# Two-layer block: gated FFNs, differential and sparse attention, state-space branch

A Trainium2 kernel in raw Bass, and a series of changes to it. Each change is traced through the code, then its result is given.

A loop of two layers runs on all five engine queues at once, with semaphores whose thresholds carry a per-layer stride such as `L * 16`. The sync engine streams weights into `raw_a` and `raw_b`; the scalar engine rounds them into `hi` copies, the vector engine subtracts to get `lo` copies, and `mm3` sums three products per matmul. Each layer runs a gated FFN, a normalisation, the input projection, attention with the state-space scan, the output projection, a second normalisation, a gate and a second FFN. The eight PSUM banks are shared by many steps, so every rewrite of a bank by the tensor engine has to be ordered after that bank's last reader. Most semaphores are posted on the producing instruction or on a drain.

## The inputs

The reference program's inputs, by name, type and shape:

~~~text
x: float32 [1, 256, 1024]
p: float32 [2, 1, 256, 256]
rel_bias: float32 [32, 8]
ffn1_w_gate: float32 [2, 1024, 2816]
ffn1_w_up: float32 [2, 1024, 2816]
ffn1_w_down: float32 [2, 2816, 1024]
ln1_g: float32 [2, 1024]
ln1_b: float32 [2, 1024]
w_in: float32 [2, 1024, 2472]
w_o: float32 [2, 1024, 1024]
da_lam_q1: float32 [2, 64]
da_lam_k1: float32 [2, 64]
da_lam_q2: float32 [2, 64]
da_lam_k2: float32 [2, 64]
da_subln_g: float32 [2, 128]
ssm_lam_re: float32 [2, 16, 64]
ssm_lam_im: float32 [2, 16, 64]
ssm_log_dt: float32 [2, 16]
ssm_b_re: float32 [2, 16, 64, 16]
ssm_b_im: float32 [2, 16, 64, 16]
ssm_c_re: float32 [2, 16, 16, 64]
ssm_c_im: float32 [2, 16, 16, 64]
ssm_d: float32 [2, 256]
ssm_w_glu: float32 [2, 256, 256]
ln2_g: float32 [2, 1024]
ln2_b: float32 [2, 1024]
ffn2_w_gate: float32 [2, 1024, 2816]
ffn2_w_up: float32 [2, 1024, 2816]
ffn2_w_down: float32 [2, 2816, 1024]
ple_w_proj: float32 [2, 256, 1024]
ple_w_gate: float32 [2, 1024, 1024]
ln3_g: float32 [2, 1024]
ln3_b: float32 [2, 1024]
~~~

## The kernel

This version passes the check below. Parts that the changes do not touch are left out, as marked.

~~~python
import math
from contextlib import ExitStack
import numpy as np
import concourse.bass as bass
from concourse import mybir
from concourse.alu_op_type import AluOpType as ALU
F32 = mybir.dt.float32
F32R = mybir.dt.float32r
ACT = mybir.ActivationFunctionType
AX = mybir.AxisListType
P = 128
D_MODEL, SEQ, DEPTH = 1024, 256, 2
PLE_DIM, D_FF = 256, 2816
KT = D_MODEL // P
NT = SEQ // P
DA_HEADS, DA_QK, DA_V = 4, 64, 128
SSM_GROUP, SSM_WIDTH, SSM_GROUPS, SSM_STATE = 16, 256, 16, 64
SA_HEADS, SA_DIM = 4, 64
IDX_HEADS, IDX_DIM = 8, 32
TOPK = SEQ // 4
REL_BUCKETS, REL_MAX_DIST = 32, 128
N_ATT = DA_HEADS + SA_HEADS
ALPHA = (2 * DEPTH) ** 0.25
LN_EPS = 1e-5
IN_SIZES = (512, 512, 512, SSM_WIDTH, 256, 64, 64, 256, 32, 8)
IN_COLS = sum(IN_SIZES)
C_Q, C_K, C_V, C_U, C_SQ, C_SK, C_SV, C_IQ, C_IK, C_IW = (sum(IN_SIZES[:i]) for i in range(10))
CHUNK = 256
CHUNKS = D_FF // CHUNK
WIN_GROUPS = 6
WIN_COLS = IN_COLS // WIN_GROUPS
assert CHUNKS * CHUNK == D_FF and WIN_COLS * WIN_GROUPS == IN_COLS and WIN_COLS % 2 == 0
A_FFN1, A_WIN = 0, CHUNKS
A_WO = A_WIN + WIN_GROUPS
A_GATE = A_WO + 2
A_FFN2 = A_GATE + 2
A_GROUPS = A_FFN2 + CHUNKS
B_FFN1, B_PROJ = 0, CHUNKS
B_FFN2 = B_PROJ + 1
B_GROUPS = B_FFN2 + CHUNKS
A_UNITS, B_UNITS = 4, 2
A_ALL, B_ALL = A_GROUPS * A_UNITS, B_GROUPS * B_UNITS
NEG = -1e30
TAKEN = -3e38
STATE_TILES = SSM_GROUPS // 2
UNITS = DA_HEADS * NT
TILE_ORDER = [*range(STATE_TILES // 2, STATE_TILES), *range(STATE_TILES // 2)]
MIX_ROWS = (0, 6, 2, 4)
SA_SCORES, SA_TURN, SA_OUT, SA_SCALE = {1: 1, 5: 0}, {3: 1, 7: 0}, {4: 1, 8: 0}, {5: 1, 9: 0}
BU_LATE, SCAN_LATE, C_LATE = {1: 6, 3: 7}, {0: 4, 2: 5, 4: 6, 6: 7}, {1: 3, 3: 4, 5: 5, 7: 6}
R_DT, R_G1, R_B1, R_G2, R_B2, R_RE, R_IM, R_D, R_SUB, ROWS = 0, 8, 16, 24, 32, 40, 48, 56, 58, 59
Q_G1, Q_B1, Q_G2, Q_B2, Q_MAG, Q_COS, Q_SIN, Q_FRE, Q_FIM, Q_MISC, NQ = range(11)
M_D, M_SUB, M_NLAM = 0, 2, 3
TWO_PI = 2 * math.pi
PI_A = 6.28125
PI_B = float(np.float32(round((TWO_PI - PI_A) * 2 ** 21) / 2 ** 21))
PI_C = float(np.float32(TWO_PI - PI_A - PI_B))
ROUND = 1.5 * 2 ** 23
def lam_init(layer):
    return 0.8 - 0.6 * math.exp(-0.3 * layer)
# ... lines 61 to 68 left out
def build(nc, a):
    ctx = ExitStack()
    with ctx:
        def sb(name, shape, dt=F32):
            return ctx.enter_context(nc.sbuf_tensor(name, shape, dt))
        def sem(name):
            return ctx.enter_context(nc.semaphore(name))
# ... lines 76 to 103 left out
        small = sb("small", [P, 8, 8])
        lams = sb("lams", [P, 2])
        lam_consts = sb("lam_consts", [P, 2, DEPTH])
        stats = sb("stats", [P, NT, 2, 6])
        mv = sb("mv", [P, NT, 2])
        var, rstd = sb("var", [P, NT]), sb("rstd", [P, NT])
        mhalf = sb("mhalf", [P, 8])
        isc = sb("isc", [P, NT, SEQ])
        top8 = sb("top8", [P, NT, 8])
        sel = sb("sel", [P, NT, SEQ])
        wis = sb("wis", [P, NT, IDX_HEADS])
        da_e = sb("da_e", [P, 2, 2, SEQ])
        da_nm = sb("da_nm", [P, 2, 2])
# ... lines 117 to 141 left out
        ps = ctx.enter_context(nc.psum_tensor("ps", [P, 8, 512], F32))
        GU, ACC, TR, MISC = 0, 2, 6, 7
        LN_BANKS = (0, 1, 6, 7)
        a_loaded = [sem(f"a_loaded{i}") for i in range(2)]
        b_loaded = [sem(f"b_loaded{i}") for i in range(2)]
        a_hi, a_lo, a_used = sem("a_hi"), sem("a_lo"), sem("a_used")
        b_hi, b_lo, b_used = sem("b_hi"), sem("b_lo"), sem("b_used")
        names = """x_loaded rows_loaded dtrow_loaded lamv_loaded sel_loaded ssm_loaded glu_loaded p_loaded
            gb_loaded gb_used ident_set causal_set dt_expanded rows_turned prm_out table_turned table_out table_stored
            bias_loaded bias_ready dt_exp sin_in sin_out lam_in lam_exp lp_ready
            x_ready turned lnT_scaled lnT_act actT_hi_ready actT_ready p_turned pT_hi_ready pT_ready
            gate_act h_ready h_turned hT_hi_ready hT_ready ffn_done acc_read var_ready rs_ready z_ready
            twiddles b_ready c_ready bc_turned in_out c_out x_updated
            win_done hp_ready kdup_ready ix_turned ix_out qk_turned qk_out ixs_done ixs_read sel_ready
            bu_done bu_out bu_used derot_ready y_ready prod_ready c_done
            das_done das_read da_max da_exp da_a da_turned da_aT da_o da_o_out ss_scaled rms_ready mix_da
            sas_done sas_read sa_max sa_exp sa_turned sa_aT_ready sa_o mix_sa
            y_full gelu_done glu_done glu_act ssm_out mix_turned mixT_hi wo_done
# ... lines 160 to 162 left out
        def mm3(pe, out, act_hi, act_lo, w_hi, w_lo, first, last):
            pe.matmul(out, act_hi, w_hi, start=first, stop=False)
            pe.matmul(out, act_hi, w_lo, start=False, stop=False)
            return pe.matmul(out, act_lo, w_hi, start=False, stop=last)
        def bc(ap, n):
            return ap.unsqueeze(ap.ndim).broadcast_to([*ap.shape, n])
        def rep(ap, n):
            return ap.unsqueeze(1).broadcast_to([ap.shape[0], n, *ap.shape[1:]])
        @block.sync
        def _(sp):
            def load(dst, src, done):
                return sp.dma_start(dst, src).then_inc(done, 16)
            def load_a(L, n, k, srcs):
                for half in range(2):
                    sp.wait_ge(a_lo, L * A_ALL + n * A_UNITS + (k * A_UNITS + 2 * half + 2))
                    for dst, src in srcs(4 * half):
                        load(dst, src, a_loaded[half])
# ... lines 180 to 183 left out
            def ffn(L, gate, up, down, a0, b0, small_loads=None, following=None):
                def gate_up(n, k, col):
                    def srcs(k0):
                        for i, w in enumerate((gate, up)):
                            yield (raw_a[:, k0:k0 + 4, i * CHUNK:(i + 1) * CHUNK],
                                   w[L, k0 * P:(k0 + 4) * P, bass.ds(col, CHUNK)]
                                   .rearrange("(k p) f -> p k f", p=P))
                    load_a(L, n, k, srcs)
                def down_rows(n, k, col):
                    load_b(L, n, k, lambda half: down[L, bass.ds(col + half * P, P), :])
                gate_up(0, a0, 0)
                if small_loads:
                    small_loads()
                with sp.Fori(0, CHUNKS - 1) as c:
                    col = sp.snap(c * CHUNK)
                    gate_up(c, a0 + 1, col + CHUNK)
                    down_rows(c, b0, col)
                if following:
                    following()
                down_rows(0, b0 + CHUNKS - 1, D_FF - CHUNK)
            def wide(w, L, c0, cols, pairs=(0, 2, 4, 6)):
                def srcs(k0):
                    for k in (k0 + 2, k0):
                        r = pairs[k // 2]
                        yield (raw_a[:, k:k + 2, 0:cols],
                               w[L, r * P:(r + 2) * P, c0:c0 + cols].rearrange("(k p) f -> p k f", p=P))
                return srcs
            def load_norm(L, g, b):
                load(gb[:, 0, :], g[bass.ds(L, 1), :].broadcast_to([P, D_MODEL]), s["gb_loaded"])
                load(gb[:, 1, :], b[bass.ds(L, 1), :].broadcast_to([P, D_MODEL]), s["gb_loaded"])
            load(x[:, :, :], a["x"][0].rearrange("(t p) d -> p t d", p=P), s["x_loaded"])
            with sp.Fori(0, DEPTH) as L:
                def small_loads():
                    load(p_nat[:, :, :], a["p"][L, 0].rearrange("(t p) d -> p t d", p=P), s["p_loaded"])
                    load(dt_row[R_DT:R_DT + 8, :], a["ssm_log_dt"][L].rearrange("(j g) -> j g", g=2), s["dtrow_loaded"])
# ... lines 219 to 225 left out
                        load(lamv[:, i, :], a[name][bass.ds(L, 1), :].broadcast_to([P, DA_QK]), s["lamv_loaded"])
                    for i, name in enumerate(("ssm_b_re", "ssm_b_im")):
                        load(b_nat[:, i, :, :], a[name][L].rearrange("(j g) p c -> (g p) j c", g=2), s["ssm_loaded"])
                    for i, name in enumerate(("ssm_c_re", "ssm_c_im")):
                        load(c_nat[:, i, :, :], a[name][L].rearrange("(t g) c p -> (g c) t p", t=2), s["ssm_loaded"])
                    load(glu[:, :, :], a["ssm_w_glu"][L].rearrange("(t p) c -> p t c", p=P), s["glu_loaded"])
                def load_w_in(i):
                    load_a(L, 0, A_WIN + i, wide(a["w_in"], L, (WIN_GROUPS - 1 - i) * WIN_COLS, WIN_COLS))
                ffn(L, a["ffn1_w_gate"], a["ffn1_w_up"], a["ffn1_w_down"], A_FFN1, B_FFN1, small_loads,
                    lambda: load_w_in(0))
                sp.wait_ge(s["gb_used"], L * 3)
                load_norm(L, a["ln1_g"], a["ln1_b"])
                for i in range(1, WIN_GROUPS):
                    load_w_in(i)
                for i in range(2):
                    load_a(L, 0, A_WO + i, wide(a["w_o"], L, i * 512, 512, MIX_ROWS))
                sp.wait_ge(s["actT_ready"], L * 16 + 12)
                load_norm(L, a["ln2_g"], a["ln2_b"])
                load_b(L, 0, B_PROJ, lambda half: a["ple_w_proj"][L, half * P:(half + 1) * P, :])
                for i in range(2):
# ... lines 246 to 249 left out
            for t in range(NT):
                sp.wait_ge(s["x_ready"], DEPTH * NT + t + 1)
                load(a["out"][0][t * P:(t + 1) * P, :], x[:, t, :], s["stored"])
            sp.wait_ge(s["stored"], NT * 16)
        @block.gpsimd
        def _(pool):
            TT, MUL, ADD, SUB = pool.tensor_tensor, ALU.mult, ALU.add, ALU.subtract
            def load_setup(dst, src, done):
                pool.dma_start(dst, src).then_inc(done, 16)
# ... lines 259 to 278 left out
            pool.wait_ge(s["table_stored"], 16)
            pool.dma_start(bias[:, :, :], a["table_rows"]).then_inc(s["bias_loaded"], 16)
            pool.wait_ge(s["bias_loaded"], 16)
            TT(bias[:, :, :], bias[:, :, :], rep(causal[:, :], N_ATT), ADD)
            pool.drain().then_inc(s["bias_ready"], 1)
            def power(L, k):
                for t in range(NT):
                    pool.wait_ge(s["var_ready"], L * 6 + 2 * k + t + 1)
                    TT(rstd[:, t:t + 1], var[:, t:t + 1], mhalf[:, 0:1], ALU.pow).then_inc(s["rs_ready"], 1)
            def update_x(L, k):
                pool.wait_ge(s["gb_loaded"], L * 96 + 32 * (k + 1))
                for t in range(NT):
                    pool.wait_ge(s["z_ready"], L * 4 + 2 * k + t + 1)
                    TT(x[:, t, :], z[:, t, :], gb[:, 0, :], MUL)
                pool.drain()
                for t in range(NT):
                    ins = TT(x[:, t, :], x[:, t, :], gb[:, 1, :], ADD)
                pool.drain().then_inc(s["x_updated"], 1)
                pool.sem_inc(s["gb_used"], 1)
# ... lines 298 to 302 left out
            with pool.Fori(0, DEPTH) as L:
                pool.wait_ge(s["lp_ready"], L + 1)
                pool.wait_ge(s["ssm_loaded"], L * 64 + 64)
                fre, fim = bc(lp[:, Q_FRE, :], SSM_GROUP), bc(lp[:, Q_FIM, :], SSM_GROUP)
                pool.wait_ge(s["x_ready"], L * NT + NT)
                for part, (f0, f1, op) in enumerate(((fre, fim, SUB), (fim, fre, ADD))):
                    TT(b_tmp[:, 0, :, :], b_nat[:, 0, :, :], f0, MUL)
# ... lines 310 to 377 left out
        def _(act):
            def hi_unit(L, n, k, p, cols=512):
                act.wait_ge(a_loaded[p // 2], L * (A_GROUPS * 32) + n * 32 + (k + 1) * 32)
                act.wait_ge(a_used, L * A_ALL + n * A_UNITS + (k * A_UNITS + p + 1))
                act.activation(hi_a[:, 2 * p:2 * p + 2, 0:cols], raw_a[:, 2 * p:2 * p + 2, 0:cols], ACT.Copy).then_inc(a_hi, 1)
            def hi_b_unit(L, m, k, u):
                act.wait_ge(b_loaded[u], L * (B_GROUPS * 16) + m * 16 + (k + 1) * 16)
                act.wait_ge(b_used, L * B_ALL + m * B_UNITS + (k * B_UNITS + u + 1))
                act.activation(hi_b[:, u, :], raw_b[:, u, :], ACT.Copy).then_inc(b_hi, 1)
            def evict(bank, dst, turned, count, done, scale=None):
                act.wait_ge(s[turned], count)
                act.activation(dst, bank, ACT.Copy).then_inc(s[done], 1)
# ... lines 390 to 398 left out
            def ffn(L, a0, b0, f, following):
                base = f * CHUNKS
                def hidden(c, k):
                    act.wait_ge(a_used, L * A_ALL + c * A_UNITS + (A_UNITS + (a0 + k) * A_UNITS + A_UNITS))
                    act.wait_ge(s["h_turned"], L * 2 * CHUNKS + c + (base + k))
                    for t in range(NT):
                        act.activation(h[:, t, :], ps[:, GU + t, 0:CHUNK], ACT.Sigmoid).then_inc(s["gate_act"], 1)
                def hidden_hi(c, k, dst=hT_hi[:, :, :]):
                    act.wait_ge(s["h_turned"], L * 2 * CHUNKS + c + (base + k + 1))
                    act.activation(dst.rearrange("p a t -> p (a t)"), ps[:, TR, :],
                                   ACT.Copy).then_inc(s["hT_hi_ready"], 1)
                for p in range(3):
                    hi_unit(L, 0, a0 + 1, p)
                hidden(0, 0)
                if not f:
                    evict(ps[:, ACC, :], pT_hi[:, :, :].rearrange("p a t -> p (a t)"), "p_turned", L + 1, "pT_hi_ready")
                hi_unit(L, 0, a0 + 1, 3)
                for u in range(2):
                    hi_b_unit(L, 0, b0, u)
                if not f:
                    parameters(L)
                with act.Fori(1, CHUNKS - 1) as c:
                    hi_unit(L, c, a0 + 1, 0)
                    hidden_hi(c, -1)
                    hi_unit(L, c, a0 + 1, 1)
                    hi_unit(L, c, a0 + 1, 2)
                    hidden(c, 0)
                    hi_unit(L, c, a0 + 1, 3)
                    for u in range(2):
                        hi_b_unit(L, c, b0, u)
                c = CHUNKS - 1
                if following:
                    hi_unit(L, 0, a0 + c + 1, 0)
                hidden_hi(0, c - 1)
                if following:
                    hi_unit(L, 0, a0 + c + 1, 1)
                    hi_unit(L, 0, a0 + c + 1, 2)
                hidden(0, c)
                if following:
                    hi_unit(L, 0, a0 + c + 1, 3)
                hidden_hi(0, c, actT_hi[:, 0:2, :])
                for u in range(2):
                    hi_b_unit(L, 0, b0 + c, u)
            def act_hi(L, k, src, sem_in, count, scale=1.0):
                b = k % 4
                act.wait_ge(s[sem_in], count)
                act.activation(actT_hi[:, 2 * b:2 * b + 2, :].rearrange("p k t -> p (k t)"), src,
                               ACT.Copy).then_inc(s["actT_hi_ready"], 1)
            def norm_turned(L, k, g, b):
                def scaled(i):
                    act.wait_ge(s["turned"], L * 12 + 4 * (k + 1) + i + 1)
                    for kk in range(2):
                        c = 2 * i + kk
                        ins = act.activation(lnT[:, c, :], ps[:, LN_BANKS[i], kk * SEQ:(kk + 1) * SEQ], ACT.Identity,
                                             bias=lp[:, b, c:c + 1], scale=lp[:, g, c:c + 1])
                    ins.then_inc(s["lnT_act"], 1)
                for i in range(4):
                    if i < 2:
                        act.wait_ge(s["lnT_scaled"], L * 4 + 2 * k + i + 1)
                    else:
                        act.wait_ge(s["lnT_act"], L * 4 + 2 * k + i - 1)
                    act.activation(actT_hi[:, 2 * i:2 * i + 2, :], lnT[:, 2 * i:2 * i + 2, :],
                                   ACT.Copy).then_inc(s["actT_hi_ready"], 1)
                    if i + 2 < 4:
                        scaled(i + 2)
            with act.Fori(0, DEPTH) as L:
                for p in range(2):
                    hi_unit(L, 0, A_FFN1, p)
                for i in range(4):
                    act.wait_ge(s["turned"], L * 12 + i + 1)
                    act.activation(actT_hi[:, 2 * i:2 * i + 2, :].rearrange("p k t -> p (k t)"),
                                   ps[:, LN_BANKS[i], :], ACT.Copy).then_inc(s["actT_hi_ready"], 1)
                for p in range(2, 4):
                    hi_unit(L, 0, A_FFN1, p)
                ffn(L, A_FFN1, B_FFN1, 0, True)
                act.wait_ge(s["bc_turned"], L * 2 + 1)
                act.activation(inT[:, :, :, :].rearrange("p a r c -> p (a r c)"), ps[:, MISC, :],
                               ACT.Copy).then_inc(s["in_out"], 1)
                act.wait_ge(s["bc_turned"], L * 2 + 2)
                cT = ps[:, TR, :].rearrange("p (r j c) -> p r j c", r=2, c=32)
                for i, (r, sign) in enumerate(((0, 1.0), (0, -1.0), (1, -1.0))):
                    ins = act.activation(outT[:, :, i, :], cT[:, r, :, :], ACT.Copy, scale=sign)
                ins.then_inc(s["c_out"], 1)
                norm_turned(L, 0, Q_G1, Q_B1)
                def copy_out(bank, dst, turned, count, done):
                    act.wait_ge(s[turned], count)
                    act.activation(dst, bank, ACT.Copy).then_inc(s[done], 1)
                def bu_out(n):
                    if n == 0:
                        act.wait_ge(s["x_updated"], L * 2 + 1)
                    if n >= 2:
                        act.wait_ge(s["bu_used"], L * STATE_TILES + n - 1)
                    copy_out(ps[:, 6, :], bu_sb[:, n % 2, :, :].rearrange("p c t -> p (c t)"),
                             "bu_done", L * STATE_TILES + n + 1, "bu_out")
                def qk_out(n):
                    dst = (kT, qT)[n // 2][:, 2 * (n % 2):2 * (n % 2) + 2, :].rearrange("p a t -> p (a t)")
                    copy_out(ps[:, n % 2, :], dst, "qk_turned", L * 4 + n + 1, "qk_out")
# ... lines 496 to 530 left out
                def mix_hi(n, bank, scale=1.0):
                    act.wait_ge(s["mix_turned"], L * 3 + n + 1)
                    act.activation(actT_hi[:, 2 * n:2 * n + 2, :].rearrange("p k t -> p (k t)"), ps[:, bank, :],
                                   ACT.Copy, scale=scale).then_inc(s["mixT_hi"], 1)
                sub = lp[:, Q_MISC, M_SUB:M_SUB + 1]
                for i in range(UNITS + 3):
                    if i < UNITS:
                        N = P * (i % 2 + 1)
                        act.wait_ge(s["da_max"], L * UNITS + i + 1)
                        for c in range(2):
                            ins = act.activation(da_e[:, i % 2, c, 0:N], da_e[:, i % 2, c, 0:N], ACT.Exp,
                                                 bias=da_nm[:, i % 2, c:c + 1], accum_out=da_sum[:, i, c:c + 1])
                        ins.then_inc(s["da_exp"], 1)
                    if 0 <= i - 2 < UNITS:
                        u = i - 2
                        act.wait_ge(s["da_turned"], L * UNITS + u + 1)
                        act.activation(aT[:, u % 2, 0:P * (u % 2 + 1)], ps[:, 4, 0:P * (u % 2 + 1)],
                                       ACT.Copy).then_inc(s["da_aT"], 1)
                    if i >= 3:
                        u = i - 3
                        hd, qb = u // 2, u % 2
                        act.wait_ge(s["da_o"], L * UNITS + u + 1)
                        act.activation(hp[:, qb, hd * DA_V:(hd + 1) * DA_V], ps[:, 5, 0:P], ACT.Copy)
                        act.activation(junk[:, :], ps[:, 5, 0:P], ACT.Square,
                                       accum_out=ss[:, qb, hd:hd + 1]).then_inc(s["da_o_out"], 1)
                    if i in BU_LATE:
                        bu_out(BU_LATE[i])
                    if i - 1 in SA_SCORES:
                        qb = SA_SCORES[i - 1]
                        N = P * (qb + 1)
# ... lines 561 to 567 left out
                        for half in range(2):
                            act.wait_ge(s["sa_turned"], L * 4 + 2 * (1 - SA_TURN[i]) + half + 1)
                            act.activation(sa_aT[:, half * 512:half * 512 + w], ps[:, 2 + half, 0:w],
                                           ACT.Copy).then_inc(s["sa_aT_ready"], 1)
                mix_hi(0, 0, sub)
                mix_hi(1, 1)
                mix_hi(2, 0, sub)
                act.wait_ge(s["y_full"], L + 1)
                act.activation(ys2[:, 1, :, :], ys2[:, 0, :, :], ACT.Gelu_apprx_tanh).then_inc(s["gelu_done"], 1)
                act.wait_ge(s["glu_done"], L + 1)
                act.activation(ysg.rearrange("p a t -> p (a t)"), ps[:, 6, :], ACT.Sigmoid).then_inc(s["glu_act"], 1)
                act.wait_ge(s["ssm_out"], L + 1)
                act.activation(actT_hi[:, 6:8, :], ysg, ACT.Copy).then_inc(s["mixT_hi"], 1)
                for p in range(4):
                    hi_unit(L, 0, A_WO + 1, p)
                for u in range(2):
                    hi_b_unit(L, 0, B_PROJ, u)
                for p in range(4):
                    hi_unit(L, 0, A_GATE, p)
                norm_turned(L, 1, Q_G2, Q_B2)
                for i in range(2):
                    for p in range(4):
                        hi_unit(L, 0, A_GATE + i + 1, p)
                    act.wait_ge(s["gate_done"], L * 2 + i + 1)
                    act.wait_ge(s["x_updated"], L * 2 + 2)
                    for t in range(NT):
                        act.activation(z[:, t, i * 512:(i + 1) * 512], ps[:, (GU, TR)[i] + t, :],
                                       ACT.Sigmoid).then_inc(s["gate_sig"], 1)
                ffn(L, A_FFN2, B_FFN2, 1, False)
        @block.vector
        def _(dve):
            TT, TS, STT = dve.tensor_tensor, dve.tensor_scalar, dve.scalar_tensor_tensor
            MUL, ADD, SUB, MAX = ALU.mult, ALU.add, ALU.subtract, ALU.max
            def flat(t):
                return t.rearrange("p a t -> p (a t)")
            def lo_unit(L, n, k, p, cols=512):
                dve.wait_ge(a_hi, L * A_ALL + n * A_UNITS + (k * A_UNITS + p + 1))
                q = slice(2 * p, 2 * p + 2)
                TT(lo_a[:, q, 0:cols], raw_a[:, q, 0:cols], hi_a[:, q, 0:cols].bitcast(F32), SUB).then_inc(a_lo, 1)
            def lo_b_unit(L, m, k, u):
                dve.wait_ge(b_hi, L * B_ALL + m * B_UNITS + (k * B_UNITS + u + 1))
                TT(lo_b[:, u, :], raw_b[:, u, :], hi_b[:, u, :].bitcast(F32), SUB).then_inc(b_lo, 1)
            re, im = prmT[:, R_RE:R_RE + 8], prmT[:, R_IM:R_IM + 8]
            sm = [small[:, i, :] for i in range(8)]
# ... lines 612 to 668 left out
            def ffn(L, a0, b0, f, following):
# ... lines 670 to 683 left out
                if not f:
# ... lines 685 to 687 left out
                    TT(flat(pT_lo[:, :, :]), ps[:, ACC, :], flat(pT_hi[:, :, :]).bitcast(F32), SUB)\
                        .then_inc(s["pT_ready"], 1)
                    parameters_in(L)
                lo_unit(L, 0, a0 + 1, 3)
# ... lines 692 to 717 left out
            def residual(L, k, t, coef, eps):
                dve.wait_ge(s["ffn_done"], L * 6 + 2 * k + t + 1)
                for half in range(2):
                    q = slice(512 * half, 512 * half + 512)
                    STT(z[:, t, q], x[:, t, q], coef, ps[:, ACC + 2 * t + half, :], MUL, ADD)
                dve.drain().then_inc(s["acc_read"], 1)
                if t == 1 and k < 2:
                    normalise(L, k, 0)
                for half in range(2):
                    dve.bn_stats(stats[:, t, half, :], z[:, t, 512 * half:512 * half + 512])
                dve.drain()
                dve.bn_aggr(mv[:, t, :], stats[:, t, :, :].rearrange("p a b -> p (a b)"))
                dve.drain()
                TS(var[:, t:t + 1], mv[:, t, 1:2], eps, None, ADD).then_inc(s["var_ready"], 1)
            def normalise(L, k, t):
                dve.wait_ge(s["rs_ready"], L * 6 + 2 * k + t + 1)
                TS(z[:, t, :], z[:, t, :], mv[:, t, 0:1], rstd[:, t:t + 1], SUB, MUL).then_inc(s["z_ready"], 1)
            def norm(L, k, coef, eps):
                for t in range(NT):
                    residual(L, k, t, coef, eps)
                normalise(L, k, 1)
            def last_norm(L):
                for t in range(NT):
                    residual(L, 2, t, 2.0, 4 * LN_EPS)
                    if t == 0:
                        dve.wait_ge(s["gb_loaded"], L * 96 + 96)
                    STT(z[:, t, :], z[:, t, :], mv[:, t, 0:1], gb[:, 0, :], SUB, MUL)
                dve.drain()
                for t in range(NT):
                    dve.wait_ge(s["rs_ready"], L * 6 + 5 + t)
                    STT(x[:, t, :], z[:, t, :], rstd[:, t:t + 1], gb[:, 1, :], MUL, ADD)\
                        .then_inc(s["x_ready"], 1)
            def norm_turned(L, k, g, b):
                for i in (0, 1):
                    dve.wait_ge(s["turned"], L * 12 + 4 * (k + 1) + i + 1)
                    for kk in range(2):
                        c = 2 * i + kk
                        ins = TS(lnT[:, c, :], ps[:, LN_BANKS[i], kk * SEQ:(kk + 1) * SEQ],
                                 lp[:, g, c:c + 1], lp[:, b, c:c + 1], MUL, ADD)
                    ins.then_inc(s["lnT_scaled"], 1)
                base = (4, 8)[k]
                for i in range(4):
                    dve.wait_ge(s["actT_hi_ready"], L * 12 + base + i + 1)
                    q = slice(2 * i, 2 * i + 2)
                    TT(actT_lo[:, q, :], lnT[:, q, :], actT_hi[:, q, :].bitcast(F32), SUB).then_inc(s["actT_ready"], 1)
            dve.sem_inc(a_lo, A_UNITS)
            dve.sem_inc(b_lo, B_UNITS)
# ... lines 765 to 771 left out
            with dve.Fori(0, DEPTH) as L:
# ... lines 773 to 788 left out
                def index_round(n):
                    qb, half = 1 - n // 2, n % 2
                    N = P * (qb + 1)
# ... lines 792 to 800 left out
                def strike_out(times):
                    for _ in range(times):
                        dve.drain()
                        for qb in range(NT):
                            N = P * (qb + 1)
                            dve.max(top8[:, qb, :], isc[:, qb, 0:N])
                        dve.drain()
                        for qb in range(NT):
                            N = P * (qb + 1)
# ... lines 810 to 819 left out
                for i in range(WIN_GROUPS):
# ... lines 821 to 850 left out
                    if i == 5:
# ... lines 852 to 854 left out
                        for qb in range(NT):
                            N = P * (qb + 1)
# ... lines 857 to 859 left out
                def rms_scaled(pair):
                    dve.wait_ge(s["da_o_out"], L * UNITS + 4 * pair + 4)
                    q = slice(2 * pair, 2 * pair + 2)
                    TS(ss[:, :, q], ss[:, :, q], 1.0 / DA_V, LN_EPS, MUL, ADD).then_inc(s["ss_scaled"], 1)
                def normalise_heads(pair):
                    dve.wait_ge(s["rms_ready"], L * 2 + pair + 1)
                    for t in range(NT):
                        m = hp[:, t, 2 * pair * DA_V:(2 * pair + 2) * DA_V].rearrange("p (h e) -> p h e", h=2)
                        TT(m, m, bc(rms[:, t, 2 * pair:2 * pair + 2], DA_V), MUL)
                    dve.drain().then_inc(s["mix_da"], 1)
                for i in range(UNITS + 3):
                    if i < UNITS:
                        hd, qb = i // 2, i % 2
                        N = P * (qb + 1)
# ... lines 874 to 881 left out
                    if 1 <= i <= UNITS:
                        u = i - 1
                        N = P * (u % 2 + 1)
                        dve.wait_ge(s["da_exp"], L * UNITS + u + 1)
                        dve.reciprocal(da_r[:, u, :], da_sum[:, u, :])
                        dve.drain()
# ... lines 888 to 903 left out
                    if i in SA_SCORES:
                        qb = SA_SCORES[i]
                        N = P * (qb + 1)
# ... lines 907 to 911 left out
                        TT(sa_e[:, :, 0:N], sa_e[:, :, 0:N], rep(sel[:, qb, 0:N], SA_HEADS), ADD)
                        dve.drain()
                        dve.tensor_reduce(sa_nm[:, qb, :], sa_e[:, :, 0:N], AX.X, MAX,
                                          negate=True).then_inc(s["sa_max"], 1)
                    if i == 8:
                        rms_scaled(0)
                    if i == 9:
                        normalise_heads(0)
                def mix_lo(n, bank, scaled):
                    dve.wait_ge(s["mixT_hi"], L * 4 + n + 1)
                    q = slice(2 * n, 2 * n + 2)
                    hi = flat(actT_hi[:, q, :]).bitcast(F32)
                    if scaled:
                        ins = STT(flat(actT_lo[:, q, :]), ps[:, bank, :], lp[:, Q_MISC, M_SUB:M_SUB + 1], hi, MUL, SUB)
                    else:
                        ins = TT(flat(actT_lo[:, q, :]), ps[:, bank, :], hi, SUB)
                    ins.then_inc(s["actT_ready"], 1)
                rms_scaled(1)
                mix_lo(0, 0, True)
                normalise_heads(1)
                mix_lo(1, 1, False)
                mix_lo(2, 0, True)
                dve.wait_ge(s["c_done"], L * STATE_TILES + STATE_TILES)
                for t in range(2):
                    ins = STT(ys2[:, 0, t, :], uT[:, t, :], lp[:, Q_MISC, M_D + t:M_D + t + 1],
                              ps[:, 7, t * SEQ:(t + 1) * SEQ], MUL, ADD)
                ins.then_inc(s["y_full"], 1)
                dve.wait_ge(s["glu_act"], L + 1)
                TT(ysg, ysg, ys2[:, 1, :, :], MUL).then_inc(s["ssm_out"], 1)
                dve.wait_ge(s["mixT_hi"], L * 4 + 4)
                TT(actT_lo[:, 6:8, :], ysg, actT_hi[:, 6:8, :].bitcast(F32), SUB).then_inc(s["actT_ready"], 1)
                for p in range(4):
                    lo_unit(L, 0, A_WO + 1, p)
                for u in range(2):
# ... lines 946 to 966 left out
        def _(pe):
            def turn(out, src):
                return pe.transpose(out, src, ident[:, :])
            def wait_a(L, n, k, p):
                pe.wait_ge(a_lo, L * A_ALL + n * A_UNITS + (A_UNITS + k * A_UNITS + p + 1))
            def group(L, n, k, bank, cols, middle=None, acts=None):
                for p in range(A_UNITS):
                    wait_a(L, n, k, p)
# ... lines 975 to 1007 left out
            def ffn(L, a0, b0, f, before_down, after_first=None, acts=None):
                base = f * CHUNKS
                def turn_h(c, k):
                    pe.wait_ge(s["h_ready"], L * 4 * CHUNKS + c * 2 + 2 * (base + k + 1))
                    for u in range(2):
                        for t in range(NT):
                            ins = turn(ps[:, TR, u * SEQ + t * P:u * SEQ + (t + 1) * P], h[:, t, u * P:(u + 1) * P])
                    ins.then_inc(s["h_turned"], 1)
                def gate_up(c, k, middle=None, acts=None):
                    pe.wait_ge(s["h_ready"], L * 4 * CHUNKS + c * 2 + 2 * (base + k))
                    group(L, c, a0 + k, GU, 2 * CHUNK, middle, acts)
                def down(c, k, hi=hT_hi, lo=hT_lo, first=False, last=False, middle=None):
                    pe.wait_ge(s["hT_ready"], L * 2 * CHUNKS + c + (base + k + 1))
                    rows2(L, c, b0 + k, hi, lo, first, last, "ffn_done", middle)
                gate_up(0, 0, acts=acts)
                if after_first:
                    after_first()
                gate_up(0, 1, lambda: turn_h(0, 0))
                before_down()
                down(0, 0, first=True)
                with pe.Fori(2, CHUNKS - 1) as c:
                    gate_up(c, 0, lambda: turn_h(c, -1))
                    down(c, -1)
                c = CHUNKS - 1
                gate_up(0, c, lambda: turn_h(0, c - 1))
                down(0, c - 1, middle=lambda: turn_h(0, c))
                down(0, c, actT_hi, actT_lo, last=True)
            def turn_norm(L, k, src, ready):
                for t in range(NT):
                    ready(t)
                    for i in range(4):
                        for kk in range(2):
                            c = 2 * i + kk
                            ins = turn(ps[:, LN_BANKS[i], kk * SEQ + t * P:kk * SEQ + (t + 1) * P],
                                       src[:, t, c * P:(c + 1) * P])
                        if t == NT - 1:
                            ins.then_inc(s["turned"], 1)
            def wait_act(L, k):
                pe.wait_ge(s["actT_ready"], L * 16 + k)
# ... lines 1047 to 1055 left out
            with pe.Fori(0, DEPTH) as L:
                def input_ready(t):
                    pe.wait_ge(s["x_ready"], L * NT + t + 1)
                turn_norm(L, 0, x, input_ready)
                def turn_small():
# ... lines 1061 to 1063 left out
                    for u in range(2):
                        for t in range(NT):
                            ins = turn(ps[:, ACC, u * SEQ + t * P:u * SEQ + (t + 1) * P], p_nat[:, t, u * P:(u + 1) * P])
                    ins.then_inc(s["p_turned"], 1)
                    pe.transpose(ps[:, ACC + 1, 0:ROWS], rows[0:ROWS, :], ident[0:ROWS, 0:ROWS])\
                        .then_inc(s["rows_turned"], 1)
                def small_out():
                    pe.wait_ge(s["prm_out"], L + 1)
                    pe.wait_ge(s["pT_ready"], L + 1)
                ffn(L, A_FFN1, B_FFN1, 0, small_out, turn_small, acts=0)
                pe.wait_ge(s["b_ready"], L + 1)
# ... lines 1075 to 1079 left out
                pe.wait_ge(s["c_ready"], L + 1)
                pe.wait_ge(s["hT_ready"], L * 2 * CHUNKS + CHUNKS)
                for part in range(2):
                    for half in range(2):
                        ins = turn(ps[:, TR, (2 * part + half) * P:(2 * part + half + 1) * P],
                                   c_exp[:, part, half, :, :].rearrange("p q d -> p (q d)"))
                ins.then_inc(s["bc_turned"], 1)
                pe.wait_ge(s["in_out"], L + 1)
                pe.wait_ge(s["c_out"], L + 1)
                turn_norm(L, 1, z, lambda t: pe.wait_ge(s["z_ready"], L * 4 + t + 1))
                def turn_block(bank, c, t, src, c0):
                    return turn(ps[:, bank, c * SEQ + t * P:c * SEQ + (t + 1) * P], src[:, t, c0:c0 + P])
                def turn_pair(bank, src, c0, done):
                    for u in range(2):
                        for t in range(NT):
                            ins = turn_block(bank, u, t, src, c0 + u * P)
                    ins.then_inc(s[done], 1)
# ... lines 1097 to 1100 left out
                def index_round(n):
                    qb, half = 1 - n // 2, n % 2
                    N = P * (qb + 1)
# ... lines 1104 to 1113 left out
                def bu(n):
# ... lines 1115 to 1119 left out
                    if n >= 1:
                        pe.wait_ge(s["bu_out"], L * STATE_TILES + n)
                    r = slice(32 * (j % 4), 32 * (j % 4) + 32)
                    for part in range(2):
# ... lines 1124 to 1126 left out
                def states_out(n):
                    j = TILE_ORDER[n]
                    if n == 0:
                        pe.wait_ge(s["ix_out"], L * 6 + 6)
                    pe.wait_ge(s["prod_ready"], L * STATE_TILES + n + 1)
                    r = slice(32 * (j % 4), 32 * (j % 4) + 32)
                    for k, (w, tw, part) in enumerate(((0, 0, 0), (1, 1, 1), (2, 1, 0), (2, 0, 1))):
                        ins = pe.matmul(ps[r, 7, (j // 4) * SEQ:(j // 4 + 1) * SEQ], outT[:, j, w, :],
                                        prod[:, tw, part, :], start=k == 0, stop=k == 3)
                    ins.then_inc(s["c_done"], 1)
# ... lines 1137 to 1184 left out
                for i in range(UNITS + 3):
                    if i < UNITS:
                        hd, qb = i // 2, i % 2
                        N = P * (qb + 1)
# ... lines 1189 to 1218 left out
                    if i in SA_SCORES:
                        qb = SA_SCORES[i]
                        N = P * (qb + 1)
# ... lines 1222 to 1242 left out
                    if i in SA_OUT:
# ... lines 1244 to 1250 left out
                        ins.then_inc(s["sa_o"], 1)
                pe.wait_ge(s["das_read"], L * UNITS + UNITS)
                pe.wait_ge(s["mix_da"], L * 2 + 1)
                turn_pair(0, hp, 0, "mix_turned")
                pe.wait_ge(s["mix_sa"], L * 2 + 2)
                turn_pair(1, hp, 768, "mix_turned")
                def glu_products():
                    pe.wait_ge(s["gelu_done"], L + 1)
                    pe.wait_ge(s["glu_loaded"], L * 16 + 16)
                    for o in range(2):
                        for t in range(2):
                            ins = pe.matmul(ps[:, 6, o * SEQ:(o + 1) * SEQ], glu[:, t, o * P:(o + 1) * P],
                                            ys2[:, 1, t, :], start=t == 0, stop=t == 1)
                    ins.then_inc(s["glu_done"], 1)
                def project(i, kt, t):
                    q = slice(t * P, (t + 1) * P)
                    return mm3(pe, ps[:, ACC + 2 * t + i, :], actT_hi[:, kt, q], actT_lo[:, kt, q],
                               hi_a[:, kt, :], lo_a[:, kt, :], kt == 0, kt == KT - 1)
                pe.wait_ge(s["da_aT"], L * UNITS + UNITS)
                for p in range(A_UNITS):
                    if p == 2:
                        pe.wait_ge(s["mix_da"], L * 2 + 2)
                        turn_pair(0, hp, 256, "mix_turned")
                        states_out(STATE_TILES - 1)
                    if p == 3:
                        glu_products()
                    wait_act(L, 8 + p + 1)
                    wait_a(L, 0, A_WO, p)
                    for kt in (2 * p, 2 * p + 1):
                        for t in range(NT):
                            ins = project(0, kt, t)
                    ins.then_inc(a_used, 1)
                pe.wait_ge(s["da_o_out"], L * UNITS + UNITS)
                for t in range(NT):
                    for kt in range(KT):
                        if t == 0 and kt % 2 == 0:
                            wait_a(L, 0, A_WO + 1, kt // 2)
                        ins = project(1, kt, t)
                        if t == NT - 1 and kt % 2 and kt < KT - 1:
                            ins.then_inc(a_used, 1)
                    ins.then_inc(s["ffn_done"], 1)
                pe.drain().then_inc(a_used, 1)
                turn_norm(L, 2, z, lambda t: pe.wait_ge(s["z_ready"], L * 4 + 2 + t + 1))
                pe.wait_ge(s["acc_read"], L * 6 + 4)
                rows2(L, 0, B_PROJ, pT_hi, pT_lo, True, True, "proj_done")
                for i in range(2):
                    group(L, 0, A_GATE + i, (GU, TR)[i], 512, acts=12 if i == 0 else None)
                    pe.drain().then_inc(s["gate_done"], 1)
                pe.wait_ge(s["gate_sig"], L * 4 + 2)
                ffn(L, A_FFN2, B_FFN2, 1, lambda: pe.wait_ge(s["ple_done"], L * 4 + 4))
INS = ["x", "p", "rel_bias", "ffn1_w_gate", "ffn1_w_up", "ffn1_w_down", "ln1_g", "ln1_b", "w_in", "w_o",
       "da_lam_q1", "da_lam_k1", "da_lam_q2", "da_lam_k2", "da_subln_g", "ssm_lam_re", "ssm_lam_im", "ssm_log_dt",
       "ssm_b_re", "ssm_b_im", "ssm_c_re", "ssm_c_im", "ssm_d", "ssm_w_glu", "ln2_g", "ln2_b", "ffn2_w_gate",
       "ffn2_w_up", "ffn2_w_down", "ple_w_proj", "ple_w_gate", "ln3_g", "ln3_b"]
def kernel(**inputs):
# ... lines 1306 to 1309 left out
    for name in INS + ["selector"]:
        v = np.ascontiguousarray(inputs[name]) if name != "selector" else bucket_selector()
        arrays[f"in_{name}"] = v
        args[name] = nc.dram_tensor(f"in_{name}", v.shape, mybir.dt.from_np(v.dtype), kind="ExternalInput").ap()
    args["out"] = nc.dram_tensor("out_x", (1, SEQ, D_MODEL), F32, kind="ExternalOutput").ap()
    table = nc.dram_tensor("bias_table", (N_ATT, P, 3 * P), F32).ap()
# ... lines 1316 to 1321 left out
~~~

## The check

Each version is built for the chip and then run in the instruction-level simulator with its race detector on. The run must end, and the outputs must be finite and agree with the reference within bounds. A version can fail by a data race (a PSUM bank conflict among them), a semaphore race, a deadlock, NaN or inf, wrong values, a read of memory that it has not written, or a refusal by the build. The simulator fills memory that was never written with NaN and refuses most reads of bytes that still belong to an earlier tile.

## Change 1, to the kernel above

~~~diff
--- before.py
+++ after.py
@@ -571,9 +571,9 @@
                                            ACT.Copy).then_inc(s["sa_aT_ready"], 1)
                 mix_hi(0, 0, sub)
                 mix_hi(1, 1)
-                mix_hi(2, 0, sub)
                 act.wait_ge(s["y_full"], L + 1)
                 act.activation(ys2[:, 1, :, :], ys2[:, 0, :, :], ACT.Gelu_apprx_tanh).then_inc(s["gelu_done"], 1)
+                mix_hi(2, 0, sub)
                 act.wait_ge(s["glu_done"], L + 1)
                 act.activation(ysg.rearrange("p a t -> p (a t)"), ps[:, 6, :], ACT.Sigmoid).then_inc(s["glu_act"], 1)
                 act.wait_ge(s["ssm_out"], L + 1)
@@ -929,13 +929,13 @@
                 rms_scaled(1)
                 mix_lo(0, 0, True)
                 normalise_heads(1)
-                mix_lo(1, 1, False)
-                mix_lo(2, 0, True)
                 dve.wait_ge(s["c_done"], L * STATE_TILES + STATE_TILES)
                 for t in range(2):
                     ins = STT(ys2[:, 0, t, :], uT[:, t, :], lp[:, Q_MISC, M_D + t:M_D + t + 1],
                               ps[:, 7, t * SEQ:(t + 1) * SEQ], MUL, ADD)
                 ins.then_inc(s["y_full"], 1)
+                mix_lo(1, 1, False)
+                mix_lo(2, 0, True)
                 dve.wait_ge(s["glu_act"], L + 1)
                 TT(ysg, ysg, ys2[:, 1, :, :], MUL).then_inc(s["ssm_out"], 1)
                 dve.wait_ge(s["mixT_hi"], L * 4 + 4)
@@ -1266,15 +1266,15 @@
                     q = slice(t * P, (t + 1) * P)
                     return mm3(pe, ps[:, ACC + 2 * t + i, :], actT_hi[:, kt, q], actT_lo[:, kt, q],
                                hi_a[:, kt, :], lo_a[:, kt, :], kt == 0, kt == KT - 1)
+                states_out(STATE_TILES - 1)
                 pe.wait_ge(s["da_aT"], L * UNITS + UNITS)
                 for p in range(A_UNITS):
                     if p == 2:
+                        glu_products()
+                    wait_act(L, 8 + p + 1)
+                    if p == 1:
                         pe.wait_ge(s["mix_da"], L * 2 + 2)
                         turn_pair(0, hp, 256, "mix_turned")
-                        states_out(STATE_TILES - 1)
-                    if p == 3:
-                        glu_products()
-                    wait_act(L, 8 + p + 1)
                     wait_a(L, 0, A_WO, p)
                     for kt in (2 * p, 2 * p + 1):
                         for t in range(NT):
~~~

The last `states_out`, the `y_full` step and the Gelu run earlier, `mix_hi(2)`, `mix_lo(1)` and `mix_lo(2)` follow them, and the second `turn_pair(0, ...)` and `glu_products` each move one step earlier in the projection loop. Two things are to be checked: whether bank 0 is rewritten only after `mix_hi(0)` and `mix_lo(0)` read it, and whether the waits from `c_done` to `mix_turned` form no cycle.

Bank 0 is read by `mix_hi(0)` and then by `mix_lo(0)`, which waits for `mixT_hi` at `L * 4 + 1`. On the vector queue `mix_lo(0)` posts `actT_ready` 9 and `mix_lo(1)` posts 10. The second `turn_pair(0, hp, 256, "mix_turned")` now follows `wait_act(L, 8 + p + 1)` with `p` = 1, which asks for 10. Both readers have finished when the tensor engine rewrites the bank.

Before the projection the tensor engine posts `mix_turned` 1 and 2, then `states_out(STATE_TILES - 1)` posts the eighth `c_done`. The vector engine, past `normalise_heads(1)` and so with `mix_da` at 2, takes `c_done`, posts `y_full`, and runs `mix_lo(1)` on `mixT_hi` 2, which `mix_hi(1)` gave. That is `actT_ready` 10, so `p` = 1 posts `mix_turned` 3.

The scalar engine runs the Gelu after `y_full`, then `mix_hi(2)` on that third count. At `p` = 2 `glu_products` finds `gelu_done`, and `mix_lo(2)` supplies 11. `glu_done`, `glu_act` and `ssm_out` then lead to 12 for `p` = 3. Each wait looks back to a step already released, so no cycle exists.

Verdict: it passes the check.

Result: the version passed the check.

## Change 2, on top of change 1

~~~diff
--- before.py
+++ after.py
@@ -107,6 +107,7 @@
         stats = sb("stats", [P, NT, 2, 6])
         mv = sb("mv", [P, NT, 2])
         var, rstd = sb("var", [P, NT]), sb("rstd", [P, NT])
+        shift = sb("shift", [P, 2])
         mhalf = sb("mhalf", [P, 8])
         isc = sb("isc", [P, NT, SEQ])
         top8 = sb("top8", [P, NT, 8])
@@ -150,7 +151,7 @@
             gb_loaded gb_used ident_set causal_set dt_expanded rows_turned prm_out table_turned table_out table_stored
             bias_loaded bias_ready dt_exp sin_in sin_out lam_in lam_exp lp_ready
             x_ready turned lnT_scaled lnT_act actT_hi_ready actT_ready p_turned pT_hi_ready pT_ready
-            gate_act h_ready h_turned hT_hi_ready hT_ready ffn_done acc_read var_ready rs_ready z_ready
+            gate_act h_ready h_turned hT_hi_ready hT_ready ffn_done acc_read var_ready rs_ready shift_ready z0_ready z1_ready
             twiddles b_ready c_ready bc_turned in_out c_out x_updated
             win_done hp_ready kdup_ready ix_turned ix_out qk_turned qk_out ixs_done ixs_read sel_ready
             bu_done bu_out bu_used derot_ready y_ready prod_ready c_done
@@ -285,10 +286,13 @@
                 for t in range(NT):
                     pool.wait_ge(s["var_ready"], L * 6 + 2 * k + t + 1)
                     TT(rstd[:, t:t + 1], var[:, t:t + 1], mhalf[:, 0:1], ALU.pow).then_inc(s["rs_ready"], 1)
+                    if t == 0 and k < 2:
+                        pool.drain()
+                        TT(shift[:, 1:2], shift[:, 0:1], rstd[:, 0:1], MUL).then_inc(s["shift_ready"], 1)
             def update_x(L, k):
                 pool.wait_ge(s["gb_loaded"], L * 96 + 32 * (k + 1))
                 for t in range(NT):
-                    pool.wait_ge(s["z_ready"], L * 4 + 2 * k + t + 1)
+                    pool.wait_ge(s[f"z{t}_ready"], L * 2 + k + 1)
                     TT(x[:, t, :], z[:, t, :], gb[:, 0, :], MUL)
                 pool.drain()
                 for t in range(NT):
@@ -444,6 +448,10 @@
                 act.wait_ge(s[sem_in], count)
                 act.activation(actT_hi[:, 2 * b:2 * b + 2, :].rearrange("p k t -> p (k t)"), src,
                                ACT.Copy).then_inc(s["actT_hi_ready"], 1)
+            def normalise(L, k):
+                act.wait_ge(s["shift_ready"], L * 2 + k + 1)
+                act.activation(z[:, 0, :], z[:, 0, :], ACT.Identity, bias=shift[:, 1:2],
+                               scale=rstd[:, 0:1]).then_inc(s["z0_ready"], 1)
             def norm_turned(L, k, g, b):
                 def scaled(i):
                     act.wait_ge(s["turned"], L * 12 + 4 * (k + 1) + i + 1)
@@ -470,6 +478,7 @@
                                    ps[:, LN_BANKS[i], :], ACT.Copy).then_inc(s["actT_hi_ready"], 1)
                 for p in range(2, 4):
                     hi_unit(L, 0, A_FFN1, p)
+                act.activation(small[:, 7, 0:1], small[:, 7, 0:1], ACT.Sigmoid)
                 ffn(L, A_FFN1, B_FFN1, 0, True)
                 act.wait_ge(s["bc_turned"], L * 2 + 1)
                 act.activation(inT[:, :, :, :].rearrange("p a r c -> p (a r c)"), ps[:, MISC, :],
@@ -479,6 +488,7 @@
                 for i, (r, sign) in enumerate(((0, 1.0), (0, -1.0), (1, -1.0))):
                     ins = act.activation(outT[:, :, i, :], cT[:, r, :, :], ACT.Copy, scale=sign)
                 ins.then_inc(s["c_out"], 1)
+                normalise(L, 0)
                 norm_turned(L, 0, Q_G1, Q_B1)
                 def copy_out(bank, dst, turned, count, done):
                     act.wait_ge(s[turned], count)
@@ -582,7 +592,10 @@
                     hi_unit(L, 0, A_WO + 1, p)
                 for u in range(2):
                     hi_b_unit(L, 0, B_PROJ, u)
-                for p in range(4):
+                for p in range(2):
+                    hi_unit(L, 0, A_GATE, p)
+                normalise(L, 1)
+                for p in range(2, 4):
                     hi_unit(L, 0, A_GATE, p)
                 norm_turned(L, 1, Q_G2, Q_B2)
                 for i in range(2):
@@ -721,21 +734,19 @@
                     q = slice(512 * half, 512 * half + 512)
                     STT(z[:, t, q], x[:, t, q], coef, ps[:, ACC + 2 * t + half, :], MUL, ADD)
                 dve.drain().then_inc(s["acc_read"], 1)
-                if t == 1 and k < 2:
-                    normalise(L, k, 0)
                 for half in range(2):
                     dve.bn_stats(stats[:, t, half, :], z[:, t, 512 * half:512 * half + 512])
                 dve.drain()
                 dve.bn_aggr(mv[:, t, :], stats[:, t, :, :].rearrange("p a b -> p (a b)"))
                 dve.drain()
+                if t == 0:
+                    TS(shift[:, 0:1], mv[:, 0, 0:1], -1.0, None, MUL)
                 TS(var[:, t:t + 1], mv[:, t, 1:2], eps, None, ADD).then_inc(s["var_ready"], 1)
-            def normalise(L, k, t):
-                dve.wait_ge(s["rs_ready"], L * 6 + 2 * k + t + 1)
-                TS(z[:, t, :], z[:, t, :], mv[:, t, 0:1], rstd[:, t:t + 1], SUB, MUL).then_inc(s["z_ready"], 1)
             def norm(L, k, coef, eps):
                 for t in range(NT):
                     residual(L, k, t, coef, eps)
-                normalise(L, k, 1)
+                dve.wait_ge(s["rs_ready"], L * 6 + 2 * k + 2)
+                TS(z[:, 1, :], z[:, 1, :], mv[:, 1, 0:1], rstd[:, 1:2], SUB, MUL).then_inc(s["z1_ready"], 1)
             def last_norm(L):
                 for t in range(NT):
                     residual(L, 2, t, 2.0, 4 * LN_EPS)
@@ -1086,7 +1097,7 @@
                 ins.then_inc(s["bc_turned"], 1)
                 pe.wait_ge(s["in_out"], L + 1)
                 pe.wait_ge(s["c_out"], L + 1)
-                turn_norm(L, 1, z, lambda t: pe.wait_ge(s["z_ready"], L * 4 + t + 1))
+                turn_norm(L, 1, z, lambda t: pe.wait_ge(s[f"z{t}_ready"], L * 2 + 1))
                 def turn_block(bank, c, t, src, c0):
                     return turn(ps[:, bank, c * SEQ + t * P:c * SEQ + (t + 1) * P], src[:, t, c0:c0 + P])
                 def turn_pair(bank, src, c0, done):
@@ -1290,7 +1301,7 @@
                             ins.then_inc(a_used, 1)
                     ins.then_inc(s["ffn_done"], 1)
                 pe.drain().then_inc(a_used, 1)
-                turn_norm(L, 2, z, lambda t: pe.wait_ge(s["z_ready"], L * 4 + 2 + t + 1))
+                turn_norm(L, 2, z, lambda t: pe.wait_ge(s[f"z{t}_ready"], L * 2 + 2))
                 pe.wait_ge(s["acc_read"], L * 6 + 4)
                 rows2(L, 0, B_PROJ, pT_hi, pT_lo, True, True, "proj_done")
                 for i in range(2):
~~~

Normalising `z[:, 0, :]` moves to the scalar engine with a GPSIMD-computed `shift`, `z_ready` splits in two, and a one-column Sigmoid on `small[:, 7, 0:1]` precedes the first `ffn`. Two things are to be checked: whether `small[:, 7, 0:1]` is written before that Sigmoid and ordered against the vector engine's uses, and whether `normalise(L, 1)` between the `A_GATE` `hi_unit` calls leaves no circular wait.

In layer 0 the scalar engine reaches the new Sigmoid after eight activations: four `hi_unit` calls into `hi_a` and four copies into `actT_hi`. Their waits name `a_loaded`, `a_used` and `turned`; the Sigmoid has no wait of its own. `small` is the vector engine's scratch, cut up by `sm = [small[:, i, :] for i in range(8)]` for the parameter work that `parameters_in(L)` starts. That call follows the `TT` that subtracts `pT_hi`, and `pT_hi` is filled by `evict(...)` inside the scalar engine's `ffn`, behind the Sigmoid on the same queue. Layer 0's parameter work therefore comes after the Sigmoid, which reads `small[:, 7, 0:1]` while it holds nothing written. The rule broken is the check's rule against reading memory that the kernel has not written.

`normalise(L, 1)` waits for `shift_ready` at `L * 2 + 2`, which goes back through `var_ready` to `ffn_done` at `L * 6 + 3`. The projection behind it uses `A_WO + 1`, whose `hi_unit` calls stand earlier on the scalar queue, so this chain does not circle. The unwritten read in layer 0 decides.

Verdict: it reads memory that it has not written, or goes out of bounds.

Result: the version read memory that it had not written, or went out of bounds.

~~~text
RuntimeError: Attempt to read data for sbuf tensor small (id: 42) accessed memory that's uninitialized
~~~

## Change 3, to the kernel above

~~~diff
--- before.py
+++ after.py
@@ -1086,7 +1086,7 @@
                 ins.then_inc(s["bc_turned"], 1)
                 pe.wait_ge(s["in_out"], L + 1)
                 pe.wait_ge(s["c_out"], L + 1)
-                turn_norm(L, 1, z, lambda t: pe.wait_ge(s["z_ready"], L * 4 + t + 1))
+                turn_norm(L, 1, z, lambda t: pe.wait_ge(s["z_ready"], L * 6 + t + 1))
                 def turn_block(bank, c, t, src, c0):
                     return turn(ps[:, bank, c * SEQ + t * P:c * SEQ + (t + 1) * P], src[:, t, c0:c0 + P])
                 def turn_pair(bank, src, c0, done):
@@ -1254,6 +1254,11 @@
                 turn_pair(0, hp, 0, "mix_turned")
                 pe.wait_ge(s["mix_sa"], L * 2 + 2)
                 turn_pair(1, hp, 768, "mix_turned")
+                pe.wait_ge(s["mix_da"], L * 2 + 2)
+                wait_act(L, 9)
+                turn_pair(0, hp, 256, "mix_turned")
+                states_out(STATE_TILES - 1)
+                pe.wait_ge(s["da_o_out"], L * UNITS + UNITS)
                 def glu_products():
                     pe.wait_ge(s["gelu_done"], L + 1)
                     pe.wait_ge(s["glu_loaded"], L * 16 + 16)
~~~

The wait of `turn_norm(L, 1, ...)` on `z_ready` gets the stride `L * 6`, and a `turn_pair(0, hp, 256, ...)` and a `states_out` with waits are added before the projection, the existing ones staying. Two things are to be checked: whether `z_ready` can reach `L * 6 + t + 1` at that point in every layer, and whether `mix_turned` and `c_done` rise per layer as their waiters count.

`norm(L, k, ...)` posts `z_ready` twice for `k` = 0 and twice for `k` = 1, four per layer. In layer 0 the new threshold `L * 6 + t + 1` is still 1 and 2. In layer 1 it asks for 7, while the count stands at 4 + 2 = 6 until the projection behind this very wait posts `ffn_done`. That would park the tensor engine, but only in layer 1; layer 0 meets another fault first.

The added `turn_pair(0, hp, 256, "mix_turned")` posts the third `mix_turned` of layer 0. This releases `mix_hi(2, 0, sub)`, which reads bank 0 on the scalar engine, and then `mix_lo(2, 0, True)`, which posts `actT_ready` 11. The old block at `p == 2` remains: it waits for `mix_da` at `L * 2 + 2`, already met, and transposes into bank 0 again. By then the tensor engine has waited for `actT_ready` no further than 10; counts 9 and 10 cover `mix_hi(0)` and `mix_hi(1)`, and 11 is awaited after the transposes. Nothing orders this rewrite after `mix_hi(2)`'s read of bank 0. `mix_turned` also rises by 4 and `c_done` by 9, against strides of 3 and 8.

Verdict: it fails with a data race.

Result: the version failed with a data race.

~~~text
PsumBankConflict: PSUM bank conflict (core 0): PE WRITE(ps) and the earlier Activation READ(ps) both use PSUM bank 0, partitions 0-31, and nothing orders them: the earlier instruction is Activation instruction #234 and engine PE is only synchronized with Activation instructions through #233. Two engines may not access one 2048-byte PSUM bank within the same 32-partition quadrant at the same time, reads included and whether or not their bytes overlap (here partitions 0-127 on Activation and 0-127 on PE): the bank is one single-ported RAM per partition and the hardware does not arbitrate. On trn2 the NEFF runs to completion and NRT reports TRAINIUM_NC_ERROR_TYPE_PSUM_COLLISION (NRT_EXEC_COMPLETED_WITH_ERR, code 1004), a colliding read can return corrupted data and a colliding Activation or DVE write is mostly dropped; measured for every pairing of a PE write, an Activation read or write and a DVE read or write in one block, clean across quadrants and across banks. Order the two with a semaphore wait, or put them on different banks. (neuron-cc's scheduler fences such pairs, in a pass concourse does not run; Tile serializes the accesses to each PSUM bank.)
[cut]
~~~
